# A change to a kernel

A Trainium2 kernel in raw Bass. Each change is traced through the code before it is run; then its result is given, and at the end why.

## The inputs

From the reference program:

~~~python
D_MODEL = 1024
BATCH = 1
SEQ = 256
DEPTH = 1
M_HEADS = 4
M_HEAD_DIM = 128
M_WIDTH = M_HEADS * M_HEAD_DIM
M_CONV = 4
M_CHUNK = 64
A_HEADS = 8
A_HEAD_DIM = 64
A_WIDTH = A_HEADS * A_HEAD_DIM
MOBA_BLOCK = 256
MOBA_TOPK = 3
Q_BLOCK = 64
ROPE_THETA = 10000.0
D_FF = ((8 * D_MODEL + 3 * 256 - 1) // (3 * 256)) * 256
N_MOD = 6
IN_SPLITS = (M_WIDTH, M_WIDTH, M_WIDTH, M_WIDTH, M_HEADS, M_HEADS, A_WIDTH, A_WIDTH, A_WIDTH, D_MODEL, D_MODEL)
D_IN = 4 * M_WIDTH + 2 * M_HEADS + 3 * A_WIDTH + 2 * D_MODEL
F_GATE_OFFSET = 4 * M_WIDTH + M_HEADS
RMS_EPS = 1e-6
DEPTH_2 = 2
N_MEM = 256
EPS = 1e-6
A_WIDTH_2 = 512
CONV_WIDTH = 3
POOL_WINDOWS = (2, 4, 8, 16)
POOL_GROUP = 128
B_WIDTH = 512
C_HEADS = 8
C_LATENT = 128
C_HEAD_DIM = 64
IDX_HEADS = 8
IDX_DIM = 64
DSA_TOPK_MAX = 256
Q_BLOCK_2 = 128
REL_BUCKETS = 32
REL_MAX_DIST = 128
D_HEADS = 4
D_KEY = 128
D_VAL = 128
CHUNK = 64
X_HEADS = 4
X_HEAD_DIM = 256
N_KEYS = 128
N_EXPERTS = 16384
PEER_HEADS = 8
PEER_TOPK = 16
def setup_inputs(seed=0):
    out = dict(first_inputs(seed))
    for name, value in second_inputs(seed + 1).items():
        if name != "x":
            out[name + "_2"] = value
    return out
def setup_inputs(seed=0):
    import zlib
    import numpy as np
    out = dict(_drawn_inputs(seed))
    spreads = {}
    factors = {'norm1_g': 7.333,
     'norm2_g': 4.44,
     'conv_b': 8.0,
     'm_norm_g': 7.896,
     'even_pool_scale_2': 3.864,
     'odd_kv_norm_2': 8.0,
     'odd_hg_norm_2': 8.0,
     'mem_norm_2': 8.0,
     'xattn_norm_2': 8.0,
     'peer_norm_2': 5.382,
     'final_norm_2': 2.826}
    for name, (base, spread) in spreads.items():
        noise = np.random.default_rng([zlib.crc32(name.encode()), seed]).standard_normal(out[name].shape)
        drawn = base * np.exp(spread * noise) if base else spread * noise
        out[name] = jnp.asarray(drawn.astype(out[name].dtype))
    for name, factor in factors.items():
        out[name] = (out[name] * factor).astype(out[name].dtype)
    return out
~~~

## The kernel

This version passes the check below. Parts that the changes do not touch are left out, as marked.

~~~python
from contextlib import ExitStack
import numpy as np
import concourse.bass as bass
from concourse import mybir
ALU = mybir.AluOpType
ACT = mybir.ActivationFunctionType
AXX = mybir.AxisListType.X
F32 = mybir.dt.float32
U32 = mybir.dt.uint32
I32 = mybir.dt.int32
F32R = mybir.dt.float32r
P = 128
S = 256
NT = S // P
D = 1024
# ... lines 16 to 21 left out
AH, ADH, AW = 8, 64, 512
DFF = 2816
NF = DFF // P
CH, CR, CDH = 8, 128, 64
IH, IDH = 8, 64
TOPK = 64
BUCKETS, MAXDIST = 32, 128
HH, HK = 4, 128
XH, XDH = 4, 256
PH, NK, PK = 8, 128, 16
NE = NK * NK
SEL = PH * PK
# ... lines 34 to 39 stand in the diff
PE_SLOTS = [r for r in range(RING) if r not in VE_SLOTS]
PE_ROWS = len(PE_SLOTS)
STEPS = SEL // RING
COLS = {}
for _n, _w in (("c", 8), ("mod1_b", 16), ("norm1", 8), ("b_qk", 8), ("conv_w", 32), ("conv_b", 8), ("even_conv", 12), ("pool_scale", 4)):
    COLS[_n] = (sum(w for _, w in COLS.values()), _w)
NCOL = sum(w for _, w in COLS.values())
CONST = {}
for _n, _w in (("ident", P), ("flip", P), ("ones", P), ("causal", 2 * S), ("tri", P), ("freq", 32), ("iota", 16)):
    CONST[_n] = (sum(w for _, w in CONST.values()), _w)
# ... lines 50 to 60 left out
class Plan:
    def __init__(self):
        self.first, self.fills = {}, []
        self.marks, self.taken = 0, {"vector": 0, "scalar": 0}
    def add(self, stage, n=1, taker="vector", marks=None):
        self.first[stage] = len(self.fills), self.marks
        for i in range(n):
            self.taken[taker] += 1
            self.fills.append((self.marks + (i + 1 if marks is None else marks), taker, self.taken[taker]))
        self.marks += n if marks is None else marks
    def mark(self, stage, i=0):
        return self.fills[self.first[stage][0] + i][0]
    def bank(self, stage, i=0):
        return (self.first[stage][0] + i) % 8
    def before(self, stage, i=0):
        n = self.first[stage][0] + i - 8
        return self.fills[n][1:] if n >= 0 else None
    def took(self, stage, i=0):
        return self.fills[self.first[stage][0] + i][1:]
def head_of(slot):
    return slot // 4 * 4 + slot % 2 * 2 + slot // 2 % 2
def place_of(slot, size):
    h = head_of(slot)
# ... lines 84 to 95 left out
def make_plan():
# ... lines 97 to 100 left out
    p.add("z_qk", 4)
# ... lines 102 to 114 left out
    p.add("w_out", 4)
    p.add("T1", 4)
    for i in range(NF // 2):
        p.add(f"ff_g{i}", taker="scalar")
        p.add(f"ff_u{i}")
        if i == 4:
            p.add("T2", 4)
    p.add("down", 4, marks=6)
# ... lines 123 to 125 left out
    p.add("e_z", 8)
    p.add("e_pool", 2)
    p.add("e_out", 4)
    for l in range(2):
        if l:
            p.add("T7", 4)
            p.add("o_ckv")
            p.add("o_ik")
# ... lines 134 to 154 left out
            p.add("o_out", 4)
        p.add(f"T{5 + 3 * l}", 4)
        p.add(f"x_q{l}", 4)
# ... lines 158 to 160 left out
        p.add(f"x_o{l}", 4)
        p.add(f"T{6 + 3 * l}", 4)
        for n in range(PH // 2):
            p.add(f"p_q{l}{n}", 2, taker="scalar")
# ... lines 165 to 172 left out
def tiles_in_order():
    t = [("ada", i) for i in range(4)]
    t += [("z_qk", 1), ("z_qk", 3)] + [("z_n", 2 * i + 1) for i in range(5)]
# ... lines 176 to 178 left out
    t += [("w_out", 1), ("w_out", 3)] + [(f"ff_u{i}", 0) for i in range(NF // 2)]
    t += [("down", i) for i in range(6)] + [("x_k0", 1), ("x_k0", 3), ("x_v0", 1), ("x_v0", 3)]
    t += [("e_z", 2 * i + 1) for i in range(4)] + [("e_out", 1), ("e_out", 3)]
    for l in range(2):
        if l:
            t += [("o_ik", 0), ("o_hf", 1), ("o_hi", 1), ("o_hg", 1), ("o_hq", 1), ("o_iq", 1), ("o_ql", 1), ("o_ql", 3)]
            t += [("o_out", 1), ("o_out", 3)]
        t += [(f"x_q{l}", 1), (f"x_q{l}", 3)]
        t += [(f"x_o{l}", 1), (f"x_o{l}", 3)]
        t += [(f"p_q{l}{n}", 1) for n in range(PH // 2)]
# ... lines 189 to 191 left out
def is_split(stage, i):
    return not (stage.startswith(("ada", "down", "x_k", "x_v", "e_out")) or stage == "merge" and i % 8 == 7)
def build(nc, io):
    plan = make_plan()
    tiles = tiles_in_order()
    tile_no = {}
    for n, (stage, _) in enumerate(tiles):
        tile_no.setdefault(stage, n)
    with ExitStack() as ctx:
        def sb(name, shape, dt=F32):
            return ctx.enter_context(nc.sbuf_tensor(name, shape, dt))
        def sem(name):
            return ctx.enter_context(nc.semaphore(name))
        X = sb("X", [P, NT, D])
# ... lines 206 to 214 stand in the diff
        small = sb("small", [P, NSMALL])
        pos_i = sb("pos_i", [P, NT], I32)
        rel_sb = sb("rel_sb", [BUCKETS, 8])
        st = sb("st", [P, 640])
        arena = sb("arena", [P, 24576])
        banks = ctx.enter_context(nc.psum_tensor("banks", [P, 8, 512], F32))
        bias_scratch = nc.dram_tensor("bias_scratch", [8, 2 * S], F32).ap()
        def area(at, *shape):
            n = int(np.prod(shape))
            v = arena[:, at:at + n]
# ... lines 225 to 260 left out
        fT = area(8712, NF, S)
        silu_g = area(14344, 2, 512)
        memT = area(0, KD, S)
        e_z = area(2048, 16, S)
# ... lines 265 to 281 left out
        p_top = area(22784, PH, PK)
        p_eid = sb("p_eid", [P, NT, SEL], U32)
        p_idx = sb("p_idx", [P, 16, PK], U32)
        p_pos = sb("p_pos", [P, PH, PK], U32)
        p_bits = sb("p_bits", [P, 2, SEL], U32)
# ... lines 287 to 292 left out
        stage_idx = sb("stage_idx", [P, 2, HALF], U32)
# ... lines 294 to 319 left out
        o_mask = area(19216, NT, S)
        o_score = area(19728, NT, S)
        o_work = area(20240, NT, S)
        o_rel = area(20752, 2, 512)
        onehot = arena[0:BUCKETS, 22048:22560]
        rb_sb = arena[0:8, 22560:23072]
        c_rep = gain[:, 0, :].rearrange("p (k n) -> p k n", k=KD)
        x_kT1 = sb("x_kT1", [P, 8, S])
        x_kTs, x_vs = [area(12928, 8, S), x_kT1], [area(14976, NT, D), area(0, NT, D)]
        mem_in = area(15368, NT, D)
# ... lines 330 to 336 stand in the diff
        named = {}
        def S_(name):
            if name not in named:
                named[name] = sem(name)
            return named[name]
        class Steps:
            def __init__(self, eng, own, name):
                self.eng, self.own, self.name, self.count = eng, S_(own), name, {}
            def __call__(self, ins, signal=None):
                s = self.own if signal is None else S_(signal)
                self.count[id(s)] = self.count.get(id(s), 0) + 1
                ins.then_inc(s, 1)
                self.eng.wait_ge(s, self.count[id(s)])
            def overlap(self, ins):
                n = self.count[id(self.own)] = self.count.get(id(self.own), 0) + 1
                ins.then_inc(self.own, 1)
                if n > 1:
                    self.eng.wait_ge(self.own, n - 1)
            def all(self):
                self.eng.wait_ge(self.own, self.count[id(self.own)])
            def free(self, ins, stage, i=0, wait=True):
# ... lines 358 to 360 left out
                if wait:
                    self.eng.wait_ge(took[who], n)
        def filled(eng, stage, i=0):
            eng.wait_ge(pe_filled, plan.mark(stage, i))
            return banks[:, plan.bank(stage, i), :]
        def after(eng, stage, i=0):
            who, n = plan.took(stage, i)
            eng.wait_ge(took[who], n)
        used, n_signals = [], 0
        for n, (stage, i) in enumerate(tiles):
            if stage == "ada":
                used.append([("ada_summed", PARTS * n + part + 1) for part in range(PARTS)])
                continue
            last = plan.first["down"][1] + i + 1 if stage == "down" else plan.mark(stage, i)
            if stage == "merge" and i % 8 == 7:
                used.append([(None, last - 1)] * 2 + [(None, last)] * 2)
                continue
            with_signal = 1 if (stage, i) == ("down", 5) else PARTS - 1
            used.append([("part_used", n_signals + part + 1) if part < with_signal else (None, last) for part in range(PARTS)])
            n_signals += with_signal
        split = [n for n, (stage, i) in enumerate(tiles) if is_split(stage, i)]
        def wait_used(eng, n, part):
# ... lines 383 to 390 stand in the diff
            v_phases, u_phases = 2 * layer + phase // 2, 2 * layer + (phase + 1) // 2
            return (u_phases * SEL + v_phases * STEPS * len(VE_SLOTS), v_phases * STEPS * PE_ROWS)
        block = ctx.enter_context(nc.Block())
        @block.sync
# ... lines 395 to 409 stand in the diff
        @block.gpsimd
        def _(po):
            def row(dst, name, at=0, n=None):
                a, w = ROWS[name]
                n = n or w
                return po.dma_start(dst, io["rows"][0:1, a + at:a + at + n].to_broadcast([P, n]))
            po.dma_start(rel_sb[:], io["rel_bias"]).then_inc(S_("rel_in"), 16)
            po.dma_start(onehot, io["onehot"]).then_inc(S_("onehot_in"), 16)
            po.dma_start(pos_i[:], io["pos"]).then_inc(S_("pos_in"), 16)
            po.wait_ge(S_("ada_summed"), 3 * PARTS)
            po.dma_start(small[:], io["small"]).then_inc(S_("small_in"), 16)
            row(b_rows, "gate_b", 0, 8 + 5 * BLK).then_inc(S_("b_rows_in"), 16)
            after(po, "bias_rows")
            po.dma_start(bias_scratch, rb_sb).then_inc(S_("scratch_written"), 16)
            row(mod[:, 2:, :].rearrange("p a b -> p (a b)"), "ada_b", 2 * D, 4 * D).then_inc(S_("ada_b_rest_in"), 16)
            row(gain[:, 1, :], "norm", D, D).then_inc(S_("gain_in1"), 16)
            row(area(0, 2 * D), "b_g").then_inc(S_("b_g_in"), 16)
            lows = [0]
            def low(stage, i=None):
                first = tile_no[stage]
                count = sum(st == stage for st, _ in tiles) if i is None else 1
# ... lines 431 to 440 stand in the diff
            row(m_row, "m_norm").then_inc(S_("m_row_in"), 16)
            def load_gain(n):
                po.wait_ge(S_("h_ready"), NT * (n - 1))
                row(gain[:, n % 2, :], "norm", n * D, D).then_inc(S_(f"gain_in{n % 2}"), 16)
            po.wait_ge(pe_filled, plan.mark("ada11"))
            load_gain(2)
            for i in (0, 1, 3, 4):
                low("merge", i)
            low("w_out", 0)
            po.wait_ge(pe_filled, plan.mark("merge", 15))
            po.dma_start(mem_in, io["mem"].rearrange("b (t p) d -> p (b t) d", p=P)).then_inc(S_("mem_in"), 16)
            low("w_out", 1)
            low("ff_u0")
            load_gain(3)
            for i in range(1, NF // 2):
                low(f"ff_u{i}")
                if i == 5:
                    load_gain(4)
            po.wait_ge(pe_filled, plan.mark("down", 3))
            po.dma_start(e_inv.rearrange("p a b -> p (a b)"), io["pool_inv"]).then_inc(S_("inv_in"), 16)
            load_gain(5)
            load_gain(6)
            low("e_z")
            def load_keys(layer):
                po.wait_ge(pe_filled, plan.mark(f"x{layer}_s3"))
                po.dma_start(p_keys.rearrange("p a b -> p (a b)"), io["keys"][layer]).then_inc(S_("keys_in"), 16)
            def gathers(layer):
                for phase in range(2 * NT):
                    table = io[("u", "v")[phase % 2] + str(layer)]
# ... lines 470 to 472 left out
                    pairs = (NT * layer + t) * (PH // 2)
                    if phase % 2 == 0:
                        po.wait_ge(S_("eid_ready"), pairs + 1)
                    def half_step(i, half, first):
                        po.tensor_copy(stage_idx[:, half, :], p_eid[:, t, bass.ds(i * RING + HALF * half, HALF)])\
                            .then_inc(idx_staged, 1)
                        po.wait_ge(idx_staged, i * 2 + (2 * n + half + 1))
                        if not first:
                            po.sem_inc(S_("gather_turns"), 1)
                        for r in range(HALF):
                            po.indirect_dma_start(rows_u[:, half * HALF + r, :], None, table,
                                                  bass.IndirectOffsetOnAxis(ap=stage_idx[:, half, r:r + 1], axis=0))\
                                .then_inc(row_landed[half * HALF + r], 16)
                    for half in range(2):
                        if phase % 2:
                            po.wait_ge(rows_used["vector"], by_v - RING + HALF * (half + 1))
                        elif n:
                            po.wait_ge(rows_used["vector"], by_v - 2 + half + 1)
                            po.wait_ge(rows_used["tensor"], by_pe - PE_ROWS + PE_ROWS // 2 * (half + 1))
                        half_step(0, half, True)
                    if phase % 2 == 0:
                        po.wait_ge(S_("eid_ready"), pairs + PH // 2)
                    with po.Fori(1, STEPS) as i:
                        for half in range(2):
                            if phase % 2:
                                po.wait_ge(rows_used["tensor"], i * PE_ROWS + (by_pe - PE_ROWS + PE_ROWS // 2 * (half + 1)))
                                po.wait_ge(rows_used["vector"], i * 2 + (by_v - 2 + half + 1))
                            else:
                                po.wait_ge(rows_used["vector"], i * RING + (by_v - RING + HALF * (half + 1)))
                            half_step(i, half, False)
            def low_cross(layer):
                low(f"x_q{layer}")
                load_keys(layer)
                low(f"x_o{layer}")
                for n in range(PH // 2):
# ... lines 508 to 516 stand in the diff
            row(kv_row, "kv_norm").then_inc(S_("odd_in"), 16)
            po.dma_start(h_mask.rearrange("p a b -> p (a b)"), io["masks"]).then_inc(S_("odd_in"), 16)
            for name in ("hf", "hi", "hg", "hq", "iq", "ql"):
                low(f"o_{name}")
            po.wait_ge(S_("hgrn_done"), 1)
            po.wait_ge(S_("scratch_written"), 16)
            for t in range(NT):
                src = bass.AP(tensor=bias_scratch.tensor, offset=P * (1 - t), ap=[[1, P], [2 * S, 8], [1, S]])
                po.dma_start(hankel[:, t, :].rearrange("p (h s) -> p h s", h=8), src).then_inc(S_("hankel_in"), 16)
            load_gain(9)
            low("o_out")
# ... lines 528 to 530 left out
        @block.tensor
        def _(pe):
            def claim(stage, i=0):
                b = plan.before(stage, i)
                if b:
                    pe.wait_ge(took[b[0]], b[1])
                return banks[:, plan.bank(stage, i), :]
            def raw(n, part):
                return wait_landed(pe, n, part).rearrange("p (k n) -> p k n", k=2)
            def product(n, fills, act):
# ... lines 541 to 548 stand in the diff
                    for (stage, i, blocks), bank in zip(fills, banks_):
                        start = part == 0
                        for out, columns, tokens, stationary in blocks:
                            for j in range(2):
                                for m, (w, a) in enumerate(pairs):
                                    x, y = w[:, j, columns], a[:, 2 * part + j, tokens]
                                    last = part == PARTS - 1 and (out, j, m) == (blocks[-1][0], 1, len(pairs) - 1)
                                    mm = pe.matmul(bank[:, out], x if stationary else y, y if stationary else x, start=start,
                                                   stop=last)
                                    start = False
                        if part == PARTS - 1:
                            mm.then_inc(pe_filled, 1)
                    if part < PARTS - 1:
# ... lines 562 to 582 left out
            def natural(stage, n_tiles, act=None, first=None, at=0):
                first = tile_no[stage] if first is None else first
                for n in range(n_tiles):
                    product(first + n, [(stage, at + 2 * n + t, [(slice(0, BLK), slice(0, BLK), cols_at(t * P, P), False)])
                                        for t in range(NT)], act)
            def attend(name, units, scores, n_keys, base, between={}):
# ... lines 589 to 593 left out
                for u, (p, t) in enumerate(units):
# ... lines 595 to 599 left out
                    if base is None:
# ... lines 601 to 610 left out
            def weighted(stage, i, t, heads, PT, values, width, n_keys, last, slot=lambda h: h):
                after(pe, last)
                bank = claim(stage, i)
                for j, h in enumerate(heads):
                    for s in range(n_keys(t)):
                        mm = pe.matmul(bank[:, j * width:(j + 1) * width], PT[:, slot(h), s, t * P:(t + 1) * P],
# ... lines 617 to 638 left out
            def ada(i):
                bank = claim(f"ada{i}")
                for part in range(PARTS):
                    w = raw(tile_no[f"ada{i}"], part)
                    for j in range(2):
                        k = 2 * part + j
                        mm = pe.matmul(bank, c_rep[:, k, :], w[:, j, :], start=(k == 0), stop=(k == KD - 1))
                    mm.then_inc(pe_filled if part == PARTS - 1 else S_("part_used"), 1)
# ... lines 647 to 652 left out
            for i in range(4):
                pe.wait_ge(S_("ada_summed"), PARTS * (i + 1))
# ... lines 655 to 659 left out
            transposed("z_qk", 2)
# ... lines 661 to 707 left out
            for t in range(NT):
                weighted("a_pv", t, t, range(AH), PT1, lambda h, s: Z[:, s, AV + h * ADH:AV + (h + 1) * ADH], ADH,
                         causal_keys, "a_t7", slot=head_of)
# ... lines 711 to 713 left out
            for c in range(2):
                n = tile_no["merge"] + 3 * c
                natural("merge", 2, first=n, at=8 * c)
# ... lines 717 to 726 left out
            natural("w_out", 2)
            norm_T(1)
            after(pe, "T1", 3)
            for i in range(NF // 2):
                product(tile_no[f"ff_u{i}"], [two_blocks(f"ff_g{i}", 0, 0), two_blocks(f"ff_u{i}", 0, 2 * P)], None)
                if i == 4:
                    norm_T(2)
            for i in range(4):
                claim("down", i)
            after(pe, f"ff_u{NF // 2 - 1}")
            for i in range(6):
                n_parts = min(PARTS, NF - PARTS * i)
                for part in range(n_parts):
                    k = PARTS * i + part
                    w = wait_landed(pe, tile_no["down"] + i, part)
                    for t in range(NT):
                        for c in range(2):
                            mm = pe.matmul(banks[:, plan.bank("down", 2 * c + t), :], fT[:, k, t * P:(t + 1) * P],
                                           w[:, c * BLK:(c + 1) * BLK], start=(k == 0), stop=(k == NF - 1))
                    mm.then_inc(pe_filled if part == n_parts - 1 else S_("part_used"), 1)
# ... lines 747 to 750 left out
            transposed("e_z", 4)
# ... lines 752 to 761 left out
            def odd():
                norm_T(7)
                after(pe, "T7", 3)
                product(tile_no["o_ik"], [
                    ("o_ckv", 0, [(cols_at(t * (P + 8), P + 8), slice(0, P + 8), cols_at(t * P, P), False) for t in range(NT)]),
                    ("o_ik", 0, [(slice(0, S), cols_at(P + 8, P), slice(0, S), True)])], None)
# ... lines 768 to 859 left out
                natural("o_out", 2)
            for l in range(2):
# ... lines 862 to 865 left out
                transposed(f"x_q{l}", 2)
                after(pe, f"x_q{l}", 3)
# ... lines 868 to 884 left out
                natural(f"x_o{l}", 2)
                norm_T(6 + 3 * l)
                after(pe, f"T{6 + 3 * l}", 3)
                for n in range(PH // 2):
                    transposed(f"p_q{l}{n}", 1)
                    if n == 0:
                        pe.wait_ge(S_("keys_in"), 16 * (l + 1))
                    after(pe, f"p_q{l}{n}", 1)
# ... lines 893 to 899 left out
                    transposed("x_k1", 2, memT)
                    natural("x_v1", 2, memT)
                for t in range(NT):
                    weighted_rows(l, t)
        @block.scalar
        def _(act):
            step = Steps(act, "scalar_step", "scalar")
            def rstd(n_heads, sums, out, width, signal=None):
                step(act.activation(out, sums, ACT.Ln, scale=1.0 / width, bias=eps_col))
# ... lines 909 to 923 stand in the diff
                    bank = filled(act, stage, i).rearrange("p (b t) -> p b t", b=4)
                    act.activation(HT_hi[:, 4 * g:4 * g + 4, t * P:(t + 1) * P], bank, ACT.Copy).then_inc(S_("hT_hi"), 1)
            def norm(n, src, ready):
                for t in range(NT):
                    ready(t)
                    at = n % 2 * NT + t
                    step(act.activation(H[:, t, :], src[:, t, :], ACT.Square, accum_out=stat(604 + at, 1)))
                    rstd(1, stat(604 + at, 1), stat(608 + at, 1), D, "rstd_ready")
            def attend(name, units, scale, PT, n_keys, base, sums):
                def probabilities(u):
# ... lines 934 to 945 left out
            def leave(name, u, p, t, PT, n_keys):
                bank = filled(act, f"{name}_t{u}")
                kt = n_keys(t)
                src = bank.rearrange("p (h s t) -> p h s t", h=2, s=NT)[:, :, 0:kt, :]
                step.free(act.activation(PT[:, 2 * p:2 * p + 2, 0:kt, t * P:(t + 1) * P], src, ACT.Copy),
                          f"{name}_t{u}")
            act.dma_start(cols[:], io["cols"]).then_inc(S_("cols_in"), 16)
            act.wait_ge(S_("cols_in"), 16)
            step(act.activation(stat(620, 8), named_cols(cols, COLS, "c"), ACT.Silu), "silu_c")
# ... lines 955 to 967 stand in the diff
            step(act.activation(qkT, qkT, ACT.Silu), "qk_ready")
            high("z_n", i=1)
            high("z_n", i=2)
            act.wait_ge(S_("angle_ready"), 1)
            step(act.activation(stat(128, 128), stat(128, 128), ACT.Sin), "sincos_ready")
            high("z_n", i=3)
            high("z_n", i=4)
            for t in range(NT):
                after(act, "z_n", 2 + t)
# ... lines 977 to 991 left out
            act.wait_ge(S_("hm_squares"), 1)
            rstd(MH, stat(96, 8), stat(104, 8), MDH, "hm_rstd")
            a_units = [(p, t) for p in range(4) for t in range(NT)]
            attend("a", a_units, ADH ** -0.5, PT1, lambda t: t + 1, 0, stat(272, NT, 8))
            high("merge")
            high("merge", i=1)
            for c in range(2):
                after(act, "merge", 8 * c + 3)
                step(act.activation(sg, sg, ACT.Sigmoid), "gate_ready")
# ... lines 1001 to 1034 stand in the diff
                        bank = filled(act, "o_hf", t)
                        step.free(act.activation(h_f[:, t, :], bank, ACT.Sigmoid), "o_hf", t)
                    high("o_hg")
                    act.wait_ge(S_("lb_diff"), 1)
                    step(act.activation(lb_row[:, 0, :], lb_row[:, 0, :], ACT.Exp))
                    step(act.activation(lb_row[:, 1, :], lb_row[:, 1, :], ACT.Exp), "lb_exp")
                    high("o_hq")
                    for t in range(NT):
                        after(act, "o_hg", t)
                        step(act.activation(h_g[:, t, :], h_g[:, t, :], ACT.Silu), "hg_ready")
                    act.wait_ge(S_("ckv_squares"), 1)
                    rstd(1, stat(288, 2), stat(290, 2), CR, "ckv_rstd")
                    high("o_iq")
# ... lines 1048 to 1050 left out
                    high("o_ql")
                    high("o_ql", i=1)
# ... lines 1053 to 1057 left out
                            step.free(act.activation(h_E[n % 2][:, 2 * i:2 * i + 2, :].rearrange("p a b -> p (a b)"), bank,
                                                     ACT.Exp), f"h_d{n}", i)
                    act.wait_ge(S_("yd_squares"), 1)
                    rstd(HH, stat(296, 8), stat(304, 8), P, "yd_rstd")
                    for u in range(8):
                        bank = filled(act, "idx", u)
                        if u >= 2:
                            act.wait_ge(S_("rel_used"), u - 1)
                        if u == 0:
                            act.wait_ge(S_("hgrn_done"), 1)
# ... lines 1068 to 1099 stand in the diff
                    act.wait_ge(S_("dots_ready"), NT * l + t + 1)
                    step(act.activation(p_act[:, t, :], p_act[:, t, :], ACT.Gelu_apprx_tanh), "gelu_ready")
                    act.wait_ge(S_("row_weights_ready"), NT * l + t + 1)
                    before = used_before(l, 2 * t + 1)[1]
                    def diagonals(i, first):
                        for j, r in enumerate(PE_SLOTS):
                            if not first:
                                act.wait_ge(rows_used["tensor"], i * PE_ROWS + (before - PE_ROWS + j + 1))
                            act.activation(diag[:, j, :], ident, ACT.Copy, scale=p_w[:, t, bass.ds(i * RING + r, 1)])\
                                .then_inc(S_("diag_ready"), 1)
# ... lines 1110 to 1117 left out
        def _(v):
# ... lines 1119 to 1125 left out
            def norm(n, src, g, shift=None, signal="h_ready", dst=H):
                for t in range(NT):
                    v.wait_ge(S_("rstd_ready"), NT * n + t + 1)
                    stt(dst[:, t, :], src[:, t, :], stat(608 + n % 2 * NT + t, 1), g, ALU.mult, ALU.mult,
                        signal if shift is None else None)
                    if shift is not None:
# ... lines 1132 to 1145 left out
            def split_T(stage):
                for i in range(4):
# ... lines 1148 to 1152 left out
                    step.free(v.tensor_tensor(HT_lo[p], bank, HT_hi[p].bitcast(F32), ALU.subtract), stage, i, wait=(i == 3))
            def take_blocks(stage, n, dst, scale=None, first=0):
                for i in range(first, first + n):
                    bank = filled(v, stage, i).rearrange("p (b t) -> p b t", b=2)
                    out = dst[:, 2 * i:2 * i + 2, :]
                    ins = v.tensor_copy(out, bank) if scale is None else v.tensor_scalar(out, bank, scale, None, ALU.mult)
                    step.free(ins, stage, i, wait=(i == first + n - 1))
            def softmax_max(name, units, mask, scale, between={}):
                for u, (p, t) in enumerate(units):
# ... lines 1162 to 1165 left out
                    if mask is None:
# ... lines 1167 to 1191 left out
            def add_to_x(stage, scale=None):
                for i in range(4):
# ... lines 1194 to 1196 left out
                    if scale is None:
# ... lines 1198 to 1237 left out
            for i in range(4):
# ... lines 1239 to 1242 left out
                step(v.tensor_tensor(HT_lo[p], h0T[p], HT_hi[p].bitcast(F32), ALU.subtract), "h0T_split")
# ... lines 1244 to 1251 left out
            for i in range(4):
                bank = filled(v, "z_qk", i)
                step(v.tensor_scalar(qk_raw[:, 2 * i, 3:], bank[:, 0:S], bq[:, 2 * i:2 * i + 1], None, ALU.add))
                step.free(v.tensor_scalar(qk_raw[:, 2 * i + 1, 3:], bank[:, S:2 * S], bq[:, 2 * i + 1:2 * i + 2], None,
                                          ALU.add), "z_qk", i)
# ... lines 1257 to 1284 left out
            ts(turns, turns, 12582912.0, ALU.subtract)
# ... lines 1286 to 1290 left out
            def rotate():
                v.wait_ge(S_("sincos_ready"), 1)
                for t in range(NT):
# ... lines 1294 to 1299 left out
                    tt(x1, tmp[0], tmp[1], ALU.subtract)
# ... lines 1301 to 1311 left out
            stt(lf, gates[:, :, 4:8], 0.0, absf, ALU.min, ALU.subtract, "logf_ready")
            bank = filled(v, "m_cum")
            step.free(v.tensor_copy(cum, bank[:, 0:8].rearrange("p (t g) -> p t g", t=NT)), "m_cum")
            tt(gcol, gates[:, :, 0:4], cum, ALU.subtract, "g_ready")
# ... lines 1316 to 1356 left out
            tt(floor, cum, negM, ALU.subtract, "m_stab_ready")
# ... lines 1358 to 1403 left out
            add_to_x("w_out", mod[:, 2, :])
            norm(1, X, mod[:, 4, :], mod[:, 3, :])
            split_T("T1")
            for i in range(NF // 2):
                after(v, f"ff_g{i}")
                bank = filled(v, f"ff_u{i}")
                f = fT[:, 2 * i:2 * i + 2, :].rearrange("p a b -> p (a b)")
                step.free(v.tensor_tensor(f, bank, silu_g[:, i % 2, :], ALU.mult), f"ff_u{i}")
# ... lines 1412 to 1415 left out
            add_to_x("down", mod[:, 5, :])
# ... lines 1417 to 1432 left out
            take_blocks("e_z", 2, e_z)
            step(v.tensor_copy(e_pv[:, :, 16:], e_z[:, 0:4, :]))
            v.wait_ge(S_("inv_in"), 16)
            for g in range(4):
# ... lines 1437 to 1444 left out
                tt(e_pool[:, g, :], e_pool[:, g, :], e_pv[:, g, 16:], ALU.subtract, "pooled_ready" if g == 3 else None)
            take_blocks("e_z", 4, e_z, first=2)
            ec = named_cols(cols, COLS, "even_conv")
            tt(e_cu[:, :, 2:], e_z[:, 8:12, :], e_z[:, 4:8, :], ALU.mult)
# ... lines 1449 to 1453 left out
            take_blocks("e_z", 2, e_z, first=6)
            tt(e_yT[:, 0:4, :], e_yT[:, 0:4, :], e_z[:, 12:16, :], ALU.mult)
# ... lines 1456 to 1466 left out
            def odd():
# ... lines 1468 to 1471 left out
                bank = filled(v, "o_ik")
                step.free(v.tensor_copy(o_ikT, bank[:, 0:S]), "o_ik")
# ... lines 1474 to 1476 left out
                tt(lb_row[:, 0, :], lb_row[:, 0, :], tmp, ALU.subtract)
                tt(lb_row[:, 1, :], lb_row[:, 1, :], tmp, ALU.subtract, "lb_diff")
# ... lines 1479 to 1574 left out
                add_to_x("o_out")
# ... lines 1576 to 1622 left out
            def top_exponents(t):
                g = p_g[:, t, :].rearrange("p (h k) -> p h k", h=PH)
                tt(g, p_top, p_top[:, :, 0:1].to_broadcast([P, PH, PK]), ALU.subtract, "top_ready")
            def row_softmax(l, t):
                g = p_g[:, t, :].rearrange("p (h k) -> p h k", h=PH)
# ... lines 1628 to 1630 left out
                tt(g, g, stat(616, 8).unsqueeze(2).to_broadcast([P, PH, PK]), ALU.mult)
# ... lines 1632 to 1661 left out
            def peer(l):
                norm(6 + 3 * l, X, gain_of(6 + 3 * l))
                split_T(f"T{6 + 3 * l}")
                for n in range(PH // 2):
# ... lines 1666 to 1676 left out
                after(v, f"p_r{l}{PH // 2 - 1}")
                for i in range(STEPS):
# ... lines 1679 to 1682 left out
                    elif i < 12 and i % 3 == 1:
                        candidates(h0, h1)
                        top_heads(h0, h1)
                    elif i < 12:
                        keys_of(1, h0, h1)
                    elif i == 12:
                        top_exponents(1)
                    elif i == 13 and l == 0:
# ... lines 1691 to 1697 left out
            for l in range(2):
# ... lines 1699 to 1702 left out
                take_blocks(f"x_q{l}", 4, x_qT)
# ... lines 1704 to 1708 left out
                add_to_x(f"x_o{l}")
                peer(l)
            norm(10, X, gain_of(10), signal="final_ready")
def constants():
# ... lines 1713 to 1724 left out
    half = ADH // 2
    put("freq", (f(10000.0) ** (-np.arange(half, dtype=f) / f(half)))[None])
# ... lines 1727 to 1744 left out
def lay_out(a):
# ... lines 1746 to 1761 left out
    t += cut(a["w_out"][0])
    for i in range(NF // 2):
        c = slice(2 * P * i, 2 * P * (i + 1))
        t.append(std(np.concatenate([a["w_gate"][0][:, c], a["w_up"][0][:, c]], 1)))
    down = np.concatenate([a["w_down"][0], np.zeros((2 * P, D), np.float32)], 0)
    t += [std(down[4 * P * i:4 * P * (i + 1)]) for i in range(6)]
# ... lines 1768 to 1770 left out
    for l in range(2):
        if l:
# ... lines 1773 to 1777 left out
            hq, hf, hi, hg = cut(wi[:, h0:h0 + 2048])
            t += [hf, hi, hg, hq] + cut(wi[:, iq0:iq0 + 512]) + cut(wi[:, 0:1024])
# ... lines 1780 to 1783 left out
    weights = np.stack(t)
# ... lines 1785 to 1799 left out
    return {"weights": weights, "cols": cols, "small": small, "rows": rows, "pos": pos, "rel_bias": a["rel_bias_2"],
            "x": a["x"], "mem": a["mem_2"], "keys": keys, "u0": a["peer_u_2"][0], "u1": a["peer_u_2"][1],
            "v0": a["peer_v_2"][0], "v1": a["peer_v_2"][1], **constants()}
def kernel(**inputs):
# ... lines 1804 to 1807 left out
    io = {n[3:]: nc.dram_tensor(n, x.shape, mybir.dt.from_np(x.dtype), kind="ExternalInput").ap() for n, x in arrays.items()}
    io["out"] = nc.dram_tensor("out_dram", (1, S, D), F32, kind="ExternalOutput").ap()
    build(nc, io)
    return run_bass_kernel_spmd(nc, [arrays], core_ids=[0]).results[0]["out_dram"]
~~~

## The check

Each version is built for the chip and then run in the instruction-level simulator with its race detector on. The run must end, and the outputs must be finite and agree with the reference within bounds. A version can fail by a data race, a semaphore race, a deadlock, NaN or inf, wrong values, a read of memory that it has not written, or a refusal by the build. The simulator fills memory that was never written with NaN and refuses most reads of bytes that still belong to an earlier tile. The race detector takes semaphore waits and drains, with what follows from them, as order. Queue order serves between TensorE's matmuls and transposes, except in the row-tile case below; on another engine it does not order a compute instruction's write after an earlier compute instruction's read, whatever the distance. It also counts as data races, when nothing orders them, two engines on one PSUM bank and 32-partition quadrant, reads included; two matmuls from different row tiles of one tiling mode into one bank and quadrant; and two Pool instructions in which different Q7 cores both read or both write the same 16 partitions, the cores being counted from each operand's start partition. A wait on an engine's compute instruction covers its earlier compute instructions. Most reads of SBUF or PSUM bytes last written under another tensor's name are refused, padding included.

## Change 1, to the kernel above

~~~diff
--- before.py
+++ after.py
@@ -34,6 +34,7 @@
 LEVELS = [128, 64, 32, 16, 8, 4, 2, 1]
 PARTS = 4
 PW = 4096 // PARTS
+RAW_RING, SPLIT_RING = 6, 3
 RING = 8
 HALF = RING // 2
 VE_SLOTS = [0, HALF]
@@ -206,9 +207,9 @@
         H = sb("H", [P, NT, D])
         HT_hi = sb("HT_hi", [P, KD, S], F32R)
         HT_lo = sb("HT_lo", [P, KD, S], F32R)
-        W = sb("W", [P, PARTS, PW])
-        W_hi = sb("W_hi", [P, PARTS, PW], F32R)
-        W_lo = sb("W_lo", [P, PARTS, PW], F32R)
+        W = sb("W", [P, RAW_RING, PW])
+        W_hi = sb("W_hi", [P, SPLIT_RING, PW], F32R)
+        W_lo = sb("W_lo", [P, SPLIT_RING, PW], F32R)
         gain = sb("gain", [P, 2, D])
         cols = sb("cols", [P, NCOL])
         const = sb("const", [P, NCONST])
@@ -330,7 +331,7 @@
         diag = area(2048, PE_ROWS, P)
         pe_filled = sem("pe_filled")
         took = {"vector": sem("vector_took"), "scalar": sem("scalar_took")}
-        part_landed = [sem(f"part_landed{i}") for i in range(PARTS)]
+        part_landed = [sem(f"part_landed{i}") for i in range(RAW_RING)]
         row_landed = [sem(f"row_landed{i}") for i in range(RING)]
         rows_used = {"vector": sem("rows_used_vector"), "tensor": sem("rows_used_tensor")}
         idx_staged = sem("idx_staged")
@@ -383,8 +384,9 @@
             name, count = used[n][part]
             eng.wait_ge(S_(name) if name else pe_filled, count)
         def wait_landed(eng, n, part):
-            eng.wait_ge(part_landed[part], 16 * (n + 1))
-            return W[:, part, :]
+            slot, turn = (PARTS * n + part) % RAW_RING, (PARTS * n + part) // RAW_RING
+            eng.wait_ge(part_landed[slot], 16 * (turn + 1))
+            return W[:, slot, :]
         def parts_before(n):
             return PARTS * split.index(n)
         def used_before(layer, phase):
@@ -395,15 +397,18 @@
         def _(sp):
             sp.dma_start(X[:], io["x"].rearrange("b (t p) d -> p (b t) d", p=P)).then_inc(S_("x_in"), 16)
             sp.dma_start(const[:], io["const"]).then_inc(S_("const_in"), 16)
-            for n in range(len(tiles)):
-                for part in range(PARTS):
-                    if n and n - 1 in split:
-                        sp.wait_ge(S_("lo_made"), parts_before(n - 1) + part + 1)
-                    elif n:
-                        wait_used(sp, n - 1, part)
-                    if n and tiles[n - 1] == ("down", 5):
-                        wait_landed(sp, n - 1, part)
-                    sp.dma_start(W[:, part, :], io["weights"][n][:, part * PW:(part + 1) * PW]).then_inc(part_landed[part], 16)
+            for m in range(PARTS * len(tiles)):
+                if m >= RAW_RING:
+                    n, part = divmod(m - RAW_RING, PARTS)
+                    if n in split:
+                        sp.wait_ge(S_("lo_made"), parts_before(n) + part + 1)
+                    else:
+                        wait_used(sp, n, part)
+                    if tiles[n] == ("down", 5):
+                        wait_landed(sp, n, part)
+                n, part = divmod(m, PARTS)
+                sp.dma_start(W[:, m % RAW_RING, :], io["weights"][n][:, part * PW:(part + 1) * PW])\
+                    .then_inc(part_landed[m % RAW_RING], 16)
             sp.wait_ge(S_("final_ready"), NT)
             sp.dma_start(io["out"].rearrange("b (t p) d -> p (b t) d", p=P), H[:]).then_inc(S_("out_written"), 16)
             sp.wait_ge(S_("out_written"), 16)
@@ -431,10 +436,11 @@
                 for n in range(first + (i or 0), first + (i or 0) + count):
                     assert parts_before(n) == lows[0]
                     for part in range(PARTS):
+                        slot = lows[0] % SPLIT_RING
                         lows[0] += 1
                         po.wait_ge(S_("hi_made"), lows[0])
-                        po.tensor_tensor(W_lo[:, part, :], W[:, part, :], W_hi[:, part, :].bitcast(F32), ALU.subtract)\
-                            .then_inc(S_("lo_made"), 1)
+                        po.tensor_tensor(W_lo[:, slot, :], W[:, (PARTS * n + part) % RAW_RING, :],
+                                         W_hi[:, slot, :].bitcast(F32), ALU.subtract).then_inc(S_("lo_made"), 1)
             low("z_qk")
             low("z_n")
             po.wait_ge(S_("m_row_free"), 1)
@@ -508,9 +514,9 @@
                     low(f"p_q{layer}{n}")
             low_cross(0)
             gathers(0)
-            low("o_ik")
             load_gain(7)
             load_gain(8)
+            low("o_ik")
             after(po, "p_v01", 1)
             row(lb_row.rearrange("p a b -> p (a b)"), "gamma").then_inc(S_("odd_in"), 16)
             row(h_row, "hg_norm").then_inc(S_("odd_in"), 16)
@@ -541,8 +547,9 @@
                 banks_ = [claim(stage, i) for stage, i, _ in fills]
                 for part in range(PARTS):
                     if act is None:
-                        pe.wait_ge(S_("lo_made"), parts_before(n) + part + 1)
-                        hi, lo = (w[:, part, :].rearrange("p (k n) -> p k n", k=2) for w in (W_hi, W_lo))
+                        q = parts_before(n) + part
+                        pe.wait_ge(S_("lo_made"), q + 1)
+                        hi, lo = (w[:, q % SPLIT_RING, :].rearrange("p (k n) -> p k n", k=2) for w in (W_hi, W_lo))
                         pairs = [(hi, HT_hi), (lo, HT_hi), (hi, HT_lo)]
                     else:
                         pairs = [(raw(n, part), act)]
@@ -909,15 +916,15 @@
                 step(act.activation(out, out, ACT.Exp, scale=-0.5), signal)
             eps_col = stat(600, 1)
             highs = [0]
-            def high(stage, half=None, i=0):
+            def high(stage, first=0, end=PARTS, i=0):
                 n = tile_no[stage] + i
-                for part in range(PARTS) if half is None else range(2 * half, 2 * half + 2):
+                for part in range(first, end):
                     q = highs[0]
                     assert q == parts_before(n) + part, (stage, i, part)
                     highs[0] += 1
-                    if q >= PARTS:
-                        wait_used(act, split[q // PARTS - 1], part)
-                    act.activation(W_hi[:, part, :], wait_landed(act, n, part), ACT.Copy).then_inc(S_("hi_made"), 1)
+                    if q >= SPLIT_RING:
+                        wait_used(act, split[(q - SPLIT_RING) // PARTS], (q - SPLIT_RING) % PARTS)
+                    act.activation(W_hi[:, q % SPLIT_RING, :], wait_landed(act, n, part), ACT.Copy).then_inc(S_("hi_made"), 1)
             def high_T(stage):
                 for i in range(4):
                     t, g = i // 2, i % 2
@@ -955,13 +962,15 @@
             act.wait_ge(S_("eps_set"), 1)
             act.wait_ge(S_("x_in"), 16)
             norm(0, X, lambda t: None)
-            high("z_qk")
             step.free(act.activation(stat(448, 2 * KD), filled(act, "ada")[:, 0:2 * KD], ACT.Copy), "ada")
             for i in range(4):
                 after(act, "T0", i)
                 t, g = i // 2, i % 2
                 p = (slice(None), slice(4 * g, 4 * g + 4), slice(t * P, (t + 1) * P))
                 act.activation(HT_hi[p], h0T[p], ACT.Copy).then_inc(S_("hT_hi"), 1)
+                if i == 0:
+                    high("z_qk", 0, 2)
+            high("z_qk", 2)
             high("z_qk", i=1)
             high("z_n")
             act.wait_ge(S_("conv_ready"), 1)
@@ -1001,34 +1010,40 @@
                 if c == 0:
                     high("merge", i=3)
                     high("merge", i=4)
-            high("w_out")
+            high("w_out", 0, 3)
             high_T("mg_T")
+            high("w_out", 3)
             high("w_out", i=1)
-            high("ff_u0", 0)
+            high("ff_u0", 0, 2)
             norm(1, X, lambda t: after(act, "w_out", 2 + t))
-            high("ff_u0", 1)
+            high("ff_u0", 2, 3)
             high_T("T1")
+            high("ff_u0", 3)
             for i in range(NF // 2):
                 if i + 1 < NF // 2:
-                    high(f"ff_u{i + 1}")
+                    high(f"ff_u{i + 1}", 0, 3)
                 bank = filled(act, f"ff_g{i}")
                 if i >= 2:
                     after(act, f"ff_u{i - 2}")
                 step.free(act.activation(silu_g[:, i % 2, :], bank, ACT.Silu), f"ff_g{i}")
+                if i + 1 < NF // 2:
+                    high(f"ff_u{i + 1}", 3)
                 if i == 2:
                     act.wait_ge(S_("mem_in"), 16)
                     norm(2, mem_in, lambda t: None)
             norm(3, X, lambda t: after(act, "down", 2 + t))
             norm(4, X, lambda t: act.wait_ge(S_("h_ready"), 3 * NT + t + 1))
-            high("e_z")
+            high("e_z", 0, 3)
             high_T("T4")
+            high("e_z", 3)
             for i in range(1, 4):
                 high("e_z", i=i)
             for l in range(2):
                 if l:
-                    high("o_ik")
+                    high("o_ik", 0, 3)
                     norm(7, X, lambda t: after(act, f"p_v0{t}", 1))
                     high_T("T7")
+                    high("o_ik", 3)
                     high("o_hf")
                     high("o_hi")
                     for t in range(NT):
@@ -1068,32 +1083,39 @@
                         step.free(act.activation(o_rel[:, u % 2, :], bank, ACT.Relu, scale=IDH ** -0.5), "idx", u)
                     attend("o", [(p, t) for t in range(NT) for p in range(4)], 1.0, o_PT, lambda t: t + 1, 12,
                            stat(272, NT, 8))
-                    high("o_out")
+                    high("o_out", 0, 3)
                     high_T("o_yT")
+                    high("o_out", 3)
                     high("o_out", i=1)
-                high(f"x_q{l}")
+                high(f"x_q{l}", 0, 2)
                 norm(5 + 3 * l, X, lambda t: after(act, "o_out" if l else "e_out", 2 + t))
+                high(f"x_q{l}", 2, 3)
                 high_T(f"T{5 + 3 * l}")
+                high(f"x_q{l}", 3)
                 high(f"x_q{l}", i=1)
                 attend(f"x{l}", [(p, t) for p in range(2) for t in range(NT)], XDH ** -0.5, x_PT, lambda t: NT,
                        8 + 12 * l, stat(272, NT, 8))
-                high(f"x_o{l}")
+                high(f"x_o{l}", 0, 3)
                 high_T(f"x_oT{l}")
+                high(f"x_o{l}", 3)
                 high(f"x_o{l}", i=1)
-                high(f"p_q{l}0", 0)
+                high(f"p_q{l}0", 0, 2)
                 norm(6 + 3 * l, X, lambda t: after(act, f"x_o{l}", 2 + t))
-                high(f"p_q{l}0", 1)
+                high(f"p_q{l}0", 2, 3)
                 high_T(f"T{6 + 3 * l}")
+                high(f"p_q{l}0", 3)
                 for n in range(PH // 2):
                     if n + 1 < PH // 2:
-                        high(f"p_q{l}{n + 1}", 0)
+                        high(f"p_q{l}{n + 1}", 0, 2)
                     for j in range(2):
                         bank = filled(act, f"p_q{l}{n}", j).rearrange("p (b t) -> p b t", b=2)
                         step.free(act.activation(p_qT[:, n % 2, 2 * j:2 * j + 2, :], bank, ACT.Copy), f"p_q{l}{n}", j)
                     if n + 1 < PH // 2:
-                        high(f"p_q{l}{n + 1}", 1)
+                        high(f"p_q{l}{n + 1}", 2, 3)
                     bank = filled(act, f"p_r{l}{n}").rearrange("p (b n) -> p b n", b=4)
                     step.free(act.activation(p_s1[:, 4 * n:4 * n + 4, :], bank, ACT.Copy), f"p_r{l}{n}")
+                    if n + 1 < PH // 2:
+                        high(f"p_q{l}{n + 1}", 3)
                 act.wait_ge(S_("top_ready"), NT * l + 1)
                 step(act.activation(p_g[:, 0, :], p_g[:, 0, :], ACT.Exp), "top_exp")
                 for t in range(NT):
~~~

### Trace

1. Hunks in order.
- Constants: `RAW_RING, SPLIT_RING = 6, 3`.
- Buffers: `W` goes from 4 to 6 slots, `W_hi` and `W_lo` from 4 to 3 each.
- `part_landed`: 4 to 6 semaphores.
- `wait_landed`: slot and turn come from the flat number `PARTS*n+part`.
- Sync loop: flat `m`, reusing a slot after part `m-6`.
- Pool `low`: `W_lo` and `W_hi` slot `q%3`, `W` slot by flat number.
- Pool order: `low("o_ik")` moves behind `load_gain(7)` and `load_gain(8)`.
- PE `product`: slot `q % SPLIT_RING`.
- ACT `high`: a range of parts, waiting for use of part `q-3`.
- ACT order: the `high` calls are cut around `T0`, `mg_T`, `T1`, the ff loop, `T4`, `T7`, `o_yT`, `x_q`, `x_o` and `p_q`.

2. Space. Before: 4+4+4 slots of 4096 bytes; after: 6+3+3. Both are 12 slots, 49152 bytes per partition, so there is no growth. Two semaphores are added; the named ones in print stay well below the 256 that the Trainium skill's overview gives.

3. Raw ring, first trips. m=0..5 write slots 0..5 freely. m=6 writes slot 0 after `divmod(0,4)` = tile 0 part 0, `ada_summed >= 1`. m=16 (`z_qk` part 0) goes to slot 4 after m=10, tile 2 part 2, `ada_summed >= 11`. Its reader computes slot 16%6=4, turn 2, and waits for 48. Slot 4 was loaded by m=4, 10 and 16, so 48 is exactly the third completion. Can two DMAs be in flight on one slot semaphore, which the skill's DMA page warns against? For a split tile, `lo_made` follows `hi_made`, which follows ACT's wait on that landing. For PE tiles the matmul waited on it. In both cases the slot's earlier DMA has therefore finished.

4. Raw ring, special tiles. `down` 5 has n_parts = min(4, 22-20) = 2. Part 0 signals `part_used`, part 1 signals `pe_filled`, and parts 2 and 3 have no reader. Sync waits for `last` on them and then calls `wait_landed(sp, n, part)` with that same old m, so the unread loads are also complete before reuse. The non-split `merge` tile waits `last-1` twice and `last` twice through the unchanged `used` table. Its product body is partly left out, but its raw slices come from `raw`, which goes through `wait_landed`.

5. Split ring data. For q=3, ACT writes `W_hi` slot 0 after `wait_used(act, split[0], 0)`; for q=6, after split[0] part 3, a `pe_filled` mark. The mark belongs to the tile's last fill, and `part_used` sits on the last matmul of the part. PE's use of q-3 had waited for `lo_made >= q-2`, so Pool had also finished reading `W_hi` there. Pool writes `W_lo` slot q%3 after `hi_made >= q+1`, whose producer had waited for PE's use of q-3. That covers the old `W_lo` reader. Writer, Pool and PE all use q%3 with q = `parts_before(n)+part`. The assertions on `highs` and `lows` keep the order: every cut call adds up to parts 0..3 (0,2 + 2,3 + 3; or 0,3 + 3).

6. Deadlock is the real question. With 3 slots, part 3 of a tile needs PE to have used part 0 of the same tile. Before, only the next tile's part 0 needed that. Each place must therefore have ACT's contribution to PE's part 0 already issued.

7. `z_qk`: parts 0 and 1 go inside the `T0` loop at i=0 and need nothing from PE's product. `high("z_qk", 2)` comes after all four `HT_hi` copies, so q=3 waits on a product whose stationary and moving data exist. Its lo comes from Pool after `bias_rows`, an order that the old second tile already required.

8. `z_n`: tile 0 part 3 is now made before `conv_ready`. Can its bank claim depend on the later silu? The claim is on the fill eight earlier. Tile 4 claims a fill no later than z_n 0 and 1 if the plan has them contiguous. Vector takes are counted in plan order, and ACT's next action is `after(act, "z_n", 2 + t)`, so those takes cannot need later ACT work. PE's lines between these products are left out; nothing printed puts an ACT result there.

9. `merge`, `w_out`, `ff_u0`: after merge tile 1, ACT waits for merge 3 to be taken, which needs that tile anyway. `w_out` 0..2 come before `high_T("mg_T")` and part 3 after it. PE can then run part 0, since Pool's `low("w_out", 0)` makes lo parts 0..2 without waiting for part 3. Pool's wait for merge 15 is behind it, and merge 15 precedes `w_out` on PE. `ff_u0` part 3 follows `high_T("T1")`; its banks are w_out 0 and 1, already taken.

10. ff loop. At i=0: ff_u1 parts 0..2 need ff_u0 filled; silu 0; then part 3 needs PE in ff_u1, claiming w_out 2 and 3. At i=4: ff_u5 part 3 comes after silu 4. PE first runs `norm_T(2)`, needing ACT's norm 2, done at i=2, and T2's claims g1, u1, g2, u2. It then claims g3 (silu 3 done) and u3 (vector). At i=9: ff_u10 part 3, after silu 9, claims g6 and u6, both behind finished silus. At i=10 nothing is made. The chain closes.

11. Gains against `low`. Part 3 now comes after a norm in several places, so Pool must have loaded that norm's gain first. For `e_z`, gain 4 is loaded at i==5. `x_q0` uses gain 5 and `p_q00` gain 6, both before `low("e_z")`. For `o_ik`, part 3 needs T7, hence norm 7, hence gain 7, and the move puts `load_gain(7)` in front. Its wait is `h_ready >= 12`, and for 8 it is 14, reached by norm 6 in `peer(0)` before `gathers(0)` can get `eid_ready`. Gain 9 is before `low("o_out")`. `p_q10` needs it and has it.

12. Odd layer. `o_hi` part 3 is made before ACT takes `o_hf`. With fills T7 (4), ckv, ik, hf (2), hi, the first hi claims T7 0, not hf. `o_hq` claims ckv and ik, whose takes stand before `lb_diff`. `o_ql` tile 1 part 3 now waits for tile 1 to start. The old code already required tile 0 finished there, and Pool lowers all six names before `hgrn_done`. The PE lines and the plan for this stretch are left out, so contiguity of `o_ql` is not verified. `odd_in` loads are later than before; the printed consumers come after `o_ik` is taken.

13. Cross and peer parts. `x_q` part 3 follows T5 or T8, and `x_o` part 3 follows `x_oT`. For `p_q` n+1, parts 0 and 1 come first, part 2 after `p_q` n is filled, part 3 after `p_r` n is taken. The old next `high(n+2, 0)` stood at that point with the same need. `keys_in` is issued before `low(x_o)`.

14. Weighing. No race or count error appears, and every cut has its ACT work before the part-3 wait. The riskiest access is ACT's overwrite of `W_hi[:, q % SPLIT_RING, :]`. It is closed by `wait_used(act, split[(q - SPLIT_RING) // PARTS], (q - SPLIT_RING) % PARTS)`, with the moved `low("o_ik")` removing the one Pool cycle. The remaining doubt is a deadlock in the unprinted PE order around `z_n` and `o_ql`. The forecast is a pass.

Verdict before the run: it passes the check (chance of passing: 88 in 100).

### Result

The version passed the check.

## Why change 1 passed

A near version deadlocked:

~~~text
DeadlockException: Deadlock detected!
simulate(): machine quiescent with 7 timeline(s) still parked — deadlock:
  Core 0: ACT waits for PE, PE waits for DVE, DVE waits for ACT.
  The program has branches, so an instruction said to be still to come may never run.
  Core 0: ACT is stuck at I-8978 (EventSemaphore, just before kernel.py:927): part_used (Sem124) is 57 and must be >= 58. PE I-3169 (Matmult, kernel.py:563) would add 1, but comes 13 instructions after I-3156, where PE is stuck; 174 more instructions would add to it.
[cut]
~~~

From that version to this one (the hunks that bear on the fault; 4 others are left out):

~~~diff
--- before.py
+++ after.py
@@ -917,7 +917,7 @@
             eps_col = stat(600, 1)
             highs = [0]
-            def high(stage, half=None, i=0):
+            def high(stage, first=0, end=PARTS, i=0):
                 n = tile_no[stage] + i
-                for part in range(PARTS) if half is None else range(2 * half, 2 * half + 2):
+                for part in range(first, end):
                     q = highs[0]
                     assert q == parts_before(n) + part, (stage, i, part)
@@ -1011,18 +1011,22 @@
                     high("merge", i=3)
                     high("merge", i=4)
-            high("w_out")
+            high("w_out", 0, 3)
             high_T("mg_T")
+            high("w_out", 3)
             high("w_out", i=1)
-            high("ff_u0", 0)
+            high("ff_u0", 0, 2)
             norm(1, X, lambda t: after(act, "w_out", 2 + t))
-            high("ff_u0", 1)
+            high("ff_u0", 2, 3)
             high_T("T1")
+            high("ff_u0", 3)
             for i in range(NF // 2):
                 if i + 1 < NF // 2:
-                    high(f"ff_u{i + 1}")
+                    high(f"ff_u{i + 1}", 0, 3)
                 bank = filled(act, f"ff_g{i}")
                 if i >= 2:
                     after(act, f"ff_u{i - 2}")
                 step.free(act.activation(silu_g[:, i % 2, :], bank, ACT.Silu), f"ff_g{i}")
+                if i + 1 < NF // 2:
+                    high(f"ff_u{i + 1}", 3)
                 if i == 2:
                     act.wait_ge(S_("mem_in"), 16)
~~~

The easiest break is a deadlock. With `SPLIT_RING` = 3, `wait_used(act, split[(q - SPLIT_RING) // PARTS], (q - SPLIT_RING) % PARTS)` makes part 3 of a tile wait until PE has used part 0 of that same tile. Everything ACT owes to that product must therefore come first.

Here `high("w_out", 0, 3)`, `high_T("mg_T")`, `high("w_out", 3)` keeps that order. The near version ran `high("w_out")` whole, ahead of `high_T("mg_T")`. Its message shows the ring of waits: ACT waits for PE, PE for DVE, DVE for ACT.

The awaited value 58 is 3*19+1. The tiles that signal before `w_out` are 2 `z_qk`, 5 `z_n`, 4 of the 6 `merge`, and 8 for `ada4` to `ada11`, an inferred count because those lines are left out. That makes 19, so 58 is part 0 of the first `w_out` tile. Extending the same count to all tiles, with four inferred `x_k1` and `x_v1` tiles from the left-out lines, gives 232 signals, equal to 57+1+174. DVE likely waits for the `hT_hi` of `mg_T`, which stands behind ACT's stuck wait.

The rule comes from the code, and the message confirms it. The other cuts follow the same rule. The moved `low("o_ik")` puts `load_gain(7)` ahead of the `o_ik` parts, the last of which now waits, through ACT and PE, for norm 7. Those near-version orders were not run past this first stop.

On a chip. No chip run of this version is shown, and a pass in the simulator leaves that open.

The trace in hindsight. The forecast was right. Step 6 states the deciding rule, and step 9 applies it to `w_out`.

Three false steps:
- Step 5: "every cut call adds up to parts 0..3 (0,2 + 2,3 + 3; or 0,3 + 3)". `z_qk` is cut 0,2 and then 2 to the end.
- Step 8: "is now made before `conv_ready`". `high("z_n")` stood there before the change; only its wait is new.
- Step 13: "The old next `high(n+2, 0)` stood at that point". For n = 2 there was no such call.

Steps 8 and 12 assumed bank contiguity from left-out plan lines, and the PE order was unseen there too. The pass settles the deadlock doubts about `z_n` and `o_ql` in the simulator.

To carry over. When a ring between engines becomes shorter than one tile's parts, check for each tile that the producer's other work for that tile's product, and the loads behind it, is issued before the first part that waits for the product itself.
